# A change to a kernel

A Trainium2 kernel in raw Bass. Each change is traced through the code before it is run; then its result is given, and at the end why.

## The inputs

From the reference program:

~~~python
D_MODEL = 1024
BATCH = 1
SEQ = 256
DEPTH = 2
N_MEM = 256
N_MIXERS = 2
D_MIX = D_MODEL
ML_HEADS = 4
ML_HEAD_DIM = 192
ML_WIDTH = ML_HEADS * ML_HEAD_DIM
ML_CHUNK = 64
RG_WIDTH = 768
RG_BLOCKS = 8
RG_BLOCK_DIM = RG_WIDTH // RG_BLOCKS
RG_CONV = 4
RG_C = 8.0
XA_HEADS = 4
XA_HEAD_DIM = 64
XA_WIDTH = XA_HEADS * XA_HEAD_DIM
PEER_HEADS = 8
PEER_KEYS = 128
PEER_EXPERTS = PEER_KEYS * PEER_KEYS
PEER_HALF = 128
PEER_QDIM = 2 * PEER_HALF
PEER_TOPK = 16
PEER_TOK_BLOCK = 128
DN_ALPHA = (2 * DEPTH) ** 0.25
DN_BETA = (8 * DEPTH) ** -0.25
LN_EPS = 1e-5
N_A = (DEPTH + 1) // 2
N_B = DEPTH // 2
ML_IN = 4 * ML_WIDTH + 2 * ML_HEADS + XA_WIDTH
RG_IN = 2 * RG_WIDTH + XA_WIDTH
A_PATTERNS = ((128, 1), (512, 4), (2048, 16))
A_GROUPS = 3
A_HEADS = 8
A_HEAD_DIM = 64
A_WIDTH = A_HEADS * A_HEAD_DIM
A_BLOCK = 128
M_HEADS = 16
M_Q_LORA = 256
M_KV_LORA = 128
M_NOPE = 64
M_ROPE = 32
M_V = 64
M_WIDTH = M_HEADS * M_V
ROPE_THETA = 10000.0
Q_BLOCK = 128
REL_BUCKETS = 32
def setup_inputs(seed=0):
    out = dict(first_inputs(seed))
    for name, value in second_inputs(seed + 1).items():
        if name != "x":
            out[name + "_2"] = value
    return out
def setup_inputs(seed=0):
    import zlib
    import numpy as np
    out = dict(_drawn_inputs(seed))
    spreads = {}
    factors = {'mlstm_norm_g': 8.0,
     'rglru_conv_b': 7.681,
     'rglru_b_a': 8.0,
     'rglru_b_x': 8.0,
     'ln1_b': 3.42,
     'peer_w_q': 7.468,
     'peer_subkeys': 7.425,
     'peer_u': 8.0,
     'peer_v': 7.449,
     'ln2_b': 3.536,
     'b_ada_2': 8.0,
     'norm_g_2': 8.0,
     'q_norm_g_2': 8.0,
     'kv_norm_g_2': 8.0,
     'rel_bias_2': 3.685,
     'final_norm_g_2': 5.678}
    for name, (base, spread) in spreads.items():
        noise = np.random.default_rng([zlib.crc32(name.encode()), seed]).standard_normal(out[name].shape)
        drawn = base * np.exp(spread * noise) if base else spread * noise
        out[name] = __import__('jax').numpy.asarray(drawn.astype(out[name].dtype))
    for name, factor in factors.items():
        out[name] = (out[name] * factor).astype(out[name].dtype)
    return out
~~~

## The kernel

This version passes the check below. Parts that the changes do not touch are left out, as marked.

~~~python
from contextlib import contextmanager
import concourse.bass as bass
import numpy as np
from concourse import mybir
F32 = mybir.dt.float32
I32 = mybir.dt.int32
U32 = mybir.dt.uint32
ALU = mybir.AluOpType
ACT = mybir.ActivationFunctionType
AX = mybir.AxisListType
P = 128
T = 256
NT = T // P
D = 1024
KD = D // P
# ... lines 16 to 27 left out
XA_H, XA_D = 4, 64
XA_W = XA_H * XA_D
PE_H, PE_K, PE_TOP = 8, 128, 16
EXPERTS = PE_K * PE_K
DA_G, DA_H, DA_D = 3, 8, 64
# ... lines 33 to 42 left out
RING = 3
SLOT = KD * 512
# ... lines 45 to 54 left out
        self.sem = nc.alloc_semaphore(name)
# ... lines 56 to 60 left out
class Chain:
    def __init__(self, eng, sem):
        self.eng, self.sem, self.base, self.steps = eng, sem, 0, 0
# ... lines 64 to 68 left out
    def loop(self, count, per_turn):
        before = self.base + self.steps
        with self.eng.Fori(0, count) as i:
            self.base, self.steps = before + i * per_turn, 0
            yield i
            assert self.steps == per_turn, self.steps
        self.base, self.steps = before + count * per_turn, 0
class Run:
    def __init__(self, first, count, cols, pieces, ktiles):
        self.first, self.count, self.cols, self.pieces, self.ktiles = first, count, cols, pieces, ktiles
class Weights:
# ... lines 80 to 83 left out
    def add(self, parts, col0, cols, count):
        ktiles = sum(p[3] for p in parts)
        pieces = []
        if len(parts) == 1:
            w, row0, rows, k = parts[0]
            if k == 1:
                h = rows // 2
                pieces = [(w, row0 + i * h, h, 1, 0, i * h) for i in range(2)]
            else:
                h = k // 2
                pieces = [(w, row0, rows, h, 0, 0), (w, row0 + h * rows, rows, k - h, h, 0)]
        else:
            at = 0
            for w, row0, rows, k in parts:
                pieces.append((w, row0, rows, k, at, 0))
                at += k
        run = Run(self.total, count, cols, [(*p, col0) for p in pieces], ktiles)
        self.runs.append(run)
        self.total += count
        return run
def groups(eng, run, body):
    n, end = run.first, run.first + run.count
    while n < end and (n % RING or n < RING):
        body(n, n - run.first, n % RING, n // RING)
        n += 1
    turns = (end - n) // RING
    if turns >= 2:
        with eng.Fori(0, turns) as i:
            for s in range(RING):
                body(n + i * RING + s, (n - run.first) + i * RING + s, s, n // RING + i)
        n += turns * RING
    while n < end:
        body(n, n - run.first, n % RING, n // RING)
        n += 1
def program(nc, a, out, probe=None):
# ... lines 119 to 129 left out
    psum = nc.alloc_psum_tensor("psum", [P, 8, 512], F32)
# ... lines 131 to 137 left out
    ring = sb([P, RING, SLOT], name="ring")
    x = sb([P, NT, D], name="x")
    xT = sb([P, KD, T], name="xT")
    memT = sb([P, KD, T], name="memT")
    phase_start = place[0]
    second_start = phase_start - KD * T * 4
    weights = Weights(ring)
    landed = [sig(f"weights_landed_{s}") for s in range(RING)]
    half_done = [sig("products_half_0"), sig("products_half_1")]
    bank_read = [[sig(f"bank_{s}_{half}_read") for half in range(2)] for s in range(RING)]
# ... lines 148 to 157 left out
    summed = sig("token_tile_summed")
# ... lines 159 to 173 left out
    dotted = sig("dots_with_u")
    coefs = sig("coefficients_ready")
    added = sig("rows_of_v_added")
    staged_q = sig("queries_staged")
    key_scores = sig("key_scores_ready")
    key_scores_read = sig("key_scores_read")
    topk_step = nc.alloc_semaphore("topk_step")
    dve_chain_sem = nc.alloc_semaphore("vector_step")
    act_chain_sem = nc.alloc_semaphore("scalar_step")
    pool_chain_sem = nc.alloc_semaphore("pool_step")
    stages = []
    def stage(**engines):
        stages.append(engines)
# ... lines 187 to 199 stand in the diff
                        for k in range(run.ktiles):
                            act = operand(k)
                            rows = act.shape[0]
                            last = pe.matmul(bank(slot, half)[:, 0:run.cols], act[:, half * P:(half + 1) * P],
                                             w[0:rows, k, :], start=(k == 0), stop=(k == run.ktiles - 1))
                    elif kind == "row":
                        c = run.cols // 2
                        for k in range(run.ktiles):
                            last = pe.matmul(bank(slot, half)[0:1, 0:c], operand(k), w[:, k, half * c:(half + 1) * c],
                                             start=(k == 0), stop=(k == run.ktiles - 1))
                    else:
                        for h, at, c0, width in blocks:
                            if h != half:
                                continue
                            for k in range(run.ktiles):
                                last = pe.matmul(bank(slot, half)[0:width, at:at + T], w[:, k, c0:c0 + width],
                                                 operand(k), start=(k == 0), stop=(k == run.ktiles - 1))
                    last.then_inc(half_done[half].sem, 1)
            groups(pe, run, body)
    def read_out(eng, half, run, fn):
        def body(n, g, slot, turn):
            eng.wait_ge(half_done[half].sem, n + 1)
            fn(g, bank(slot, half)).then_inc(bank_read[slot][half].sem, 1)
        groups(eng, run, body)
    def read_both(eng, run, fn):
        def body(n, g, slot, turn):
            for half in range(2):
                eng.wait_ge(half_done[half].sem, n + 1)
                fn(g, half, bank(slot, half)).then_inc(bank_read[slot][half].sem, 1)
        groups(eng, run, body)
    def at(g, width):
        return bass.ds(g * width, width)
    def transpose_stage(pairs):
        base, base_out = moved.claim(len(pairs)), moved_out.claim(len(pairs))
        def tensor(pe):
            for j, (src, dst) in enumerate(pairs):
# ... lines 236 to 238 left out
                for t in range(NT):
                    last = pe.transpose(psum[0:rows, j % 8, t * P:(t + 1) * P], src(t), ident[:, :])
                last.then_inc(moved.sem, 1)
        def vector(dve):
            for j, (src, dst) in enumerate(pairs):
                dve.wait_ge(moved.sem, base + j + 1)
                dve.tensor_copy(dst, psum[0:dst.shape[0], j % 8, 0:T]).then_inc(moved_out.sem, 1)
# ... lines 246 to 308 left out
    def attention_stage(steps, scale, soft, prob, prob_t, small):
        n = len(steps)
        s0, b0, e0, t0, c0, o0, w0 = (q.claim(n) for q in (scored, biased, exped, turned, copied, attended, normed))
        def bank_s(j):
            return psum[:, 2 * (j % 2):2 * (j % 2) + 2, :].rearrange("p a b -> p (a b)")
        def bank_t(j):
            return psum[:, 4:6, :].rearrange("p a b -> p (a b)")
        def tensor(pe):
            def scores(j):
                if j >= 2:
                    pe.wait_ge(biased.sem, b0 + j - 1)
                for c, q, k in steps[j]["scores"]:
                    last = pe.matmul(bank_s(j)[:, c:c + k.shape[1]], q, k, start=True, stop=True)
                last.then_inc(scored.sem, 1)
            scores(0)
            for j in range(n):
                if j + 1 < n:
                    scores(j + 1)
# ... lines 327 to 330 left out
                for c in range(w // P):
                    last = pe.transpose(bank_t(j)[:, c * P:(c + 1) * P], prob[:, j % 2, c * P:(c + 1) * P], ident[:, :])
                last.then_inc(turned.sem, 1)
# ... lines 334 to 336 left out
                for c, val in enumerate(steps[j]["values"]):
                    last = pe.matmul(psum[:, 6 + j % 2, 0:val.shape[1]], prob_t[:, j % 2, c * P:(c + 1) * P], val,
                                     start=(c == 0), stop=(c == w // P - 1))
                last.then_inc(attended.sem, 1)
        def vector(dve):
            v = chains["vector"]
            def finish(j):
# ... lines 344 to 346 left out
                steps[j]["write"](dve, psum[:, 6 + j % 2, :], small[:, 2, j % 2:j % 2 + 1]).then_inc(normed.sem, 1)
# ... lines 348 to 360 left out
        def scalar(act):
            def copy(j):
                w = steps[j]["width"]
                act.wait_ge(turned.sem, t0 + j + 1)
                if j >= 2:
                    act.wait_ge(attended.sem, o0 + j - 1)
                act.copy(prob_t[:, j % 2, 0:w], bank_t(j)[:, 0:w]).then_inc(copied.sem, 1)
            for j in range(n):
# ... lines 369 to 375 left out
                if j >= 1:
                    copy(j - 1)
            copy(n - 1)
# ... lines 379 to 402 left out
    transpose_stage([(lambda t, c=c: x[:, t, c * P:(c + 1) * P], xT[:, c, :]) for c in range(KD)]
                    + [(lambda t, c=c: mem_tok[:, t, c * P:(c + 1) * P], memT[:, c, :]) for c in range(KD)])
    def x_transposes():
        transpose_stage([(lambda t, c=c: x[:, t, c * P:(c + 1) * P], xT[:, c, :]) for c in range(KD)])
# ... lines 407 to 428 left out
    def cross_attention(layer, xqT, kmT, vm, mix):
# ... lines 430 to 432 left out
        for h in range(XA_H):
            lo = XA_D * (h % 2)
            for t in range(NT):
                steps.append(dict(
                    scores=[(0, xqT[lo:lo + XA_D, h // 2, t * P:(t + 1) * P], kmT[lo:lo + XA_D, h // 2, :])],
# ... lines 438 to 442 left out
    def kv_jobs(layer, kmT, vm):
        w = a["xattn_w_kv"][layer]
        rk = weights.add([(w, 0, P, KD)], 0, XA_W, 1)
        rv = weights.add([(w, 0, P, KD)], XA_W, XA_W, 1)
        mem_k = lambda k: memT[:, k, :]
        jobs = [(rk, "features", mem_k, [(0, 0, 0, P), (1, 0, P, P)]), (rv, "tokens", mem_k, None)]
        def scalar(act):
            read_out(act, 0, rk, lambda g, b: act.copy(kmT[:, 0, :], b[:, 0:T]))
            read_out(act, 0, rv, lambda g, b: act.copy(vm[:, 0, :], b[:, 0:XA_W]))
        def vector(dve):
            read_out(dve, 1, rk, lambda g, b: dve.tensor_copy(kmT[:, 1, :], b[:, 0:T]))
            read_out(dve, 1, rv, lambda g, b: dve.tensor_copy(vm[:, 1, :], b[:, 0:XA_W]))
        return jobs, scalar, vector
    def residual_product(parts, cols, operand):
        run = weights.add(parts, 0, cols, D // cols)
        def tensor(pe):
            product(pe, [(run, "tokens", operand, None)])
        def vector(dve):
            read_both(dve, run, lambda g, t, b: dve.scalar_tensor_tensor(
# ... lines 462 to 464 left out
    def mlstm_layer(layer):
        place[0] = phase_start
        w = a["mlstm_w_in"][layer // 2]
# ... lines 468 to 483 left out
        bg = a["mlstm_b_gates"][layer // 2]
        need, load = load_params([
            (bi[:, :], column(bg[0:ML_H], ML_H)), (bf[:, :], column(bg[ML_H:2 * ML_H], ML_H)),
            (normg[:, :], row(a["mlstm_norm_g"][layer // 2], P, ML_W)),
            (gain[:, :], row(a["ln1_g"][layer], P, D)), (shift[:, :], row(a["ln1_b"][layer], P, D))])
        qk = weights.add([(w, 0, P, KD)], 0, 384, 4)
        rv = weights.add([(w, 0, P, KD)], 2 * ML_W, 384, 2)
        ro = weights.add([(w, 0, P, KD)], 3 * ML_W, 384, 2)
        rg = weights.add([(w, 0, P, KD)], 4 * ML_W, 2 * ML_H + XA_W, 1)
        kvj, kv_act, kv_dve = kv_jobs(layer, kmT, vm)
        x_k = lambda k: xT[:, k, :]
        def tensor(pe):
            product(pe, [
                (qk, "features", x_k, [(0, 0, 0, 96), (0, T, 96, 96), (1, 0, 192, 96), (1, T, 288, 96)]),
                (rv, "tokens", x_k, None), (ro, "tokens", x_k, None),
                (rg, "features", x_k, [(0, 0, 0, ML_H), (0, T, ML_H, ML_H), (1, 0, 8, P), (1, T, 8 + P, P)])] + kvj)
        def two(b, rows):
            return b[0:rows, :].rearrange("p (a t) -> p a t", a=2)
        def scalar(act):
            load(act)
            read_out(act, 0, qk, lambda g, b: act.copy(qkT[:, bass.ds(g * 4, 2), :], two(b, 96)))
            read_out(act, 0, rv, lambda g, b: act.copy(vext[:, 0, bass.ds(g * 2, 2), 0:ML_D],
                                                       b[:, 0:384].rearrange("p (h d) -> p h d", h=2)))
            read_out(act, 0, ro, lambda g, b: act.activation(so[:, 0, at(g, 384)], b[:, 0:384], ACT.Sigmoid))
# ... lines 508 to 511 left out
            read_out(act, 0, rg, gates)
            kv_act(act)
        def vector(dve):
            read_out(dve, 1, qk, lambda g, b: dve.tensor_copy(qkT[:, bass.ds(g * 4 + 2, 2), :], two(b, 96)))
            read_out(dve, 1, rv, lambda g, b: dve.tensor_copy(vext[:, 1, bass.ds(g * 2, 2), 0:ML_D],
                                                              b[:, 0:384].rearrange("p (h d) -> p h d", h=2)))
            read_out(dve, 1, ro, lambda g, b: dve.tensor_copy(so[:, 1, at(g, 384)], b[:, 0:384]))
            dve.memset(vext[:, :, :, ML_D:ML_D + 1], 1.0)
            read_out(dve, 1, rg, lambda g, b: dve.tensor_copy(xqT[:, :, :], two(b, P)))
# ... lines 521 to 550 left out
        def tensor(pe):
            for t in range(NT):
                pe.transpose(psum[:, t, 0:ML_H], am[:, t * P:(t + 1) * P], ident[0:ML_H, 0:ML_H])
                pe.transpose(psum[:, 2 + t, 0:ML_H], z2[:, t * P:(t + 1) * P], ident[0:ML_H, 0:ML_H])
            for h in range(ML_H):
                pe.matmul(psum[:, 4 + h // 2, (h % 2) * T:(h % 2) * T + T], head_rows[:, h, :], mrun[:, :],
                          start=True, stop=True)
        stage(tensor=tensor)
        def vector(dve):
            for t in range(NT):
                dve.tensor_copy(cols[:, t, 0, :], psum[:, t, 0:ML_H])
                dve.tensor_copy(cols[:, t, 1, :], psum[:, 2 + t, 0:ML_H])
# ... lines 563 to 566 left out
        def tensor(pe):
            for h in range(n):
                if h >= 2:
                    pe.wait_ge(normed.sem, w0 + h - 1)
                for s, off, width in spans:
                    for d in range(2):
                        last = pe.matmul(psum[:, h % 2, off:off + width], qkT[:, 8 + 2 * h + d, s * P:(s + 1) * P],
                                         qkT[:, 2 * h + d, s * P:T], start=(d == 0), stop=(d == 1))
                last.then_inc(scored.sem, 1)
        def vector(dve):
            v = chains["vector"]
            def exponents(h):
                for s, off, width in spans:
                    v(dve.scalar_tensor_tensor(
                        out=w_t[:, h % 2, off:off + width],
                        in0=psum[:, 4 + h // 2, (h % 2) * T + s * P:(h % 2) * T + T], scalar=cols[:, s, 0, h:h + 1],
# ... lines 583 to 585 left out
            for h in range(n):
# ... lines 587 to 591 left out
                for s, off, width in spans:
                    ins = dve.scalar_tensor_tensor(out=p_t[:, h, s, s * P:T], in0=psum[:, h % 2, off:off + width],
# ... lines 594 to 606 left out
        def tensor(pe):
            for j, (h, t) in enumerate(items2):
                for s in range(t + 1):
                    pe.matmul(psum[:, j, 0:ML_D + 1], p_t[:, h, s, t * P:(t + 1) * P], vext[:, s, h, :],
# ... lines 611 to 617 left out
        def vector(dve):
            v = chains["vector"]
            for j, (h, t) in enumerate(items2):
                v(dve.tensor_copy(num[:, t, h, :], psum[:, j, 0:ML_D + 1]))
# ... lines 622 to 645 left out
        cross_attention(layer, xqT, kmT, vm, mix)
        mixT = sb([P, KD, T], name="mixT")
        transpose_stage([(lambda t, c=c: mix[:, t, c * P:(c + 1) * P], mixT[:, c, :]) for c in range(KD)])
        residual_product([(a["w_out"][layer], 0, P, KD)], 512, lambda k: mixT[:, k, :])
        layer_norm_stage(gain, shift)
        x_transposes()
    def rglru_layer(layer):
        place[0] = phase_start
        j2 = layer // 2
# ... lines 655 to 669 left out
        need, load = load_params(
            [(cw[:, k, :], per_channel(a["rglru_conv_w"][j2, k])) for k in range(CONV)] + [
# ... lines 672 to 675 left out
                (gain[:, :], row(a["ln1_g"][layer], P, D)), (shift[:, :], row(a["ln1_b"][layer], P, D))])
        rgate = weights.add([(w, 0, P, KD)], 0, 384, 2)
        rxr = weights.add([(w, 0, P, KD)], RG_W, 384, 2)
        rxq = weights.add([(w, 0, P, KD)], 2 * RG_W, XA_W, 1)
        kvj, kv_act, kv_dve = kv_jobs(layer, kmT, vm)
        x_k = lambda k: xT[:, k, :]
        four = [(0, 0, 0, 96), (0, T, 96, 96), (1, 0, 192, 96), (1, T, 288, 96)]
        def tensor(pe):
            product(pe, [(rgate, "features", x_k, four), (rxr, "features", x_k, four),
                         (rxq, "features", x_k, [(0, 0, 0, P), (1, 0, P, P)])] + kvj)
        def two(b):
            return b[0:RG_B, :].rearrange("p (a t) -> p a t", a=2)
        def scalar(act):
            load(act)
            read_both(act, rgate, lambda g, h, b: act.activation(gate[:, bass.ds(g * 4 + 2 * h, 2), :], two(b), ACT.Gelu))
            read_out(act, 0, rxr, lambda g, b: act.copy(xr[:, bass.ds(g * 4, 2), CONV - 1:], two(b)))
            read_out(act, 0, rxq, lambda g, b: act.copy(xqT[:, 0, :], b[:, 0:T]))
            kv_act(act)
        def vector(dve):
            dve.memset(xr[:, :, 0:CONV - 1], 0.0)
            read_out(dve, 1, rxr, lambda g, b: dve.tensor_copy(xr[:, bass.ds(g * 4 + 2, 2), CONV - 1:], two(b)))
            read_out(dve, 1, rxq, lambda g, b: dve.tensor_copy(xqT[:, 1, :], b[:, 0:T]))
# ... lines 698 to 712 left out
        def tensor(pe):
            for m, wm in enumerate((wa, wx)):
                for g in range(RG_G):
                    pe.matmul(psum[0:RG_B, 4 * m + g // 2, (g % 2) * T:(g % 2) * T + T], wm[:, g, :], xc[:, g, :],
# ... lines 717 to 740 left out
        def scalar(act):
# ... lines 742 to 744 left out
            for g in range(RG_G):
                c(act.activation(r[:, g, :], psum[0:RG_B, g // 2, (g % 2) * T:(g % 2) * T + T], ACT.Sigmoid,
                                 bias=ba[:, g:g + 1]))
            for g in range(RG_G):
                ins = act.activation(i_g[:, g, :], psum[0:RG_B, 4 + g // 2, (g % 2) * T:(g % 2) * T + T], ACT.Sigmoid,
# ... lines 750 to 764 left out
        cross_attention(layer, xqT, kmT, vm, Shift())
        transpose_stage([(lambda t, c=c: mix[:, t, c * P:(c + 1) * P], haT[:, c, :]) for c in range(2)])
        residual_product([(a["w_out"][layer], 0, RG_B, RG_G), (a["w_out"][layer], RG_W, P, 2)], 256,
# ... lines 768 to 770 left out
    def peer(layer):
# ... lines 772 to 774 left out
        n = NT * PE_H
        gain, shift = sb([P, D], name="ln2_g"), sb([P, D], name="ln2_b")
        sk = sb([P, 2, P], name="subkeys")
        skT = sb([P, 2, P], name="subkeysT")
        qT = sb([P, NT, 2 * PE_H, P], name="peer_qT")
        ids = sb([P, n * K], U32, name="expert_ids")
        gw = sb([P, n * K], name="gate_weights")
        qs = sb([P, 2, P], name="q_staged")
# ... lines 783 to 786 left out
        scores = sb([P, 2 * P], name="key_scores")
        cand = sb([P, K, K], name="sums")
# ... lines 789 to 791 left out
        ab = sb([P, 2, K], U32, name="key_places")
        abf = sb([P, 2, K], name="key_places_f")
        hot = sb([P, K, K], name="one_hot")
        sel = sb([P, 2, K], name="chosen_keys")
        ge = sb([P, K], name="gate_exp")
        gkf, gki = sb([P, K], name="gate_turns"), sb([P, K], I32, name="gate_power")
        gsum = sb([P, 1], name="gate_sum")
        rows = sb([P, GATHER, 2 * D], name="expert_rows")
        products = sb([P, 2, D], name="products_with_u")
        idx = sb([P, 2, GATHER], U32, name="slot_ids")
        dots = sb([P, GATHER], name="dots")
        gel = sb([P, GATHER], name="gelu_dots")
        coef = sb([P, GATHER], name="coefs")
        diag = sb([P, GATHER, P], name="coefs_on_diagonal")
# ... lines 806 to 812 stand in the diff
        q0, k0, r0, i0 = staged_q.claim(n), key_scores.claim(n), key_scores_read.claim(n), routed.claim(n)
        a0, e0 = gates_reduced.claim(n), gates_exped.claim(n)
        g0 = [gathered[s].claim(16 * (slots // GATHER)) for s in range(GATHER)]
        dt0, cf0, ad0 = dotted.claim(slots), coefs.claim(slots // PAIR), added.claim(slots)
        sum0 = summed.claim(NT)
        base, base_out = moved.claim(1), moved_out.claim(1)
# ... lines 819 to 845 stand in the diff
                if not isinstance(m, int) or m >= 1:
                    pe.wait_ge(key_scores_read.sem, r0 + m)
                for s in range(2):
                    last = pe.matmul(scores_bank(m)[:, s * P:(s + 1) * P], qs[:, s, :], skT[:, s, :],
                                     start=True, stop=True)
                last.then_inc(key_scores.sem, 1)
            def zero_sum(t, start):
                for half in range(2):
                    last = pe.matmul(sums[t][half], zeros[:, 0:P], x[:, t, half * 512:(half + 1) * 512],
# ... lines 855 to 866 stand in the diff
                        pe.wait_ge(coefs.sem, cf0 + m * (K // PAIR) + s // PAIR + 1)
                    for half in range(2):
# ... lines 869 to 893 stand in the diff
            wide = lambda x2: x2.unsqueeze(2).to_broadcast([P, K, K])
# ... lines 895 to 901 stand in the diff
                    v(dve.match_replace(wk[:, s, :], sv[:, s, 0:8], sc, LOWEST))
                    v(dve.max(sv[:, s, 8:16], wk[:, s, :]))
                    v(dve.max_index(si[:, s, 0:8], sv[:, s, 0:8], sc))
                    v(dve.max_index(si[:, s, 8:16], sv[:, s, 8:16], wk[:, s, :]))
                dve.tensor_copy(sif[:, :, :], si[:, :, :]).then_inc(key_scores_read.sem, 1)
                v(dve.tensor_tensor(cand[:, :, :], wide(sv[:, 0, :]), tall(sv[:, 1, :]), ALU.add))
            def best_experts(v, m):
                v(dve.max(bv[:, 0:8], flat(cand[:, :, :])))
                v(dve.match_replace(flat(cleft[:, :, :]), bv[:, 0:8], flat(cand[:, :, :]), LOWEST))
                v(dve.max(bv[:, 8:16], flat(cleft[:, :, :])))
                v(dve.max_index(bidx[:, 0:8], bv[:, 0:8], flat(cand[:, :, :])))
                v(dve.max_index(bidx[:, 8:16], bv[:, 8:16], flat(cleft[:, :, :])))
                v(dve.tensor_scalar(ab[:, 0, :], bidx[:, :], 4, None, ALU.logical_shift_right))
                v(dve.tensor_scalar(ab[:, 1, :], bidx[:, :], K - 1, None, ALU.bitwise_and))
# ... lines 916 to 920 left out
                v(dve.tensor_scalar(sel[:, 0, :], sel[:, 0, :], float(PE_K), float(layer * EXPERTS), ALU.mult, ALU.add))
# ... lines 922 to 930 left out
            def dot(m, t, s):
                at_ = s % GATHER
                dve.wait_ge(gathered[at_].sem, g0[at_] + (m * turns + s // GATHER) * 16 + 16)
                if not isinstance(m, int) or m * K + s >= 2:
# ... lines 935 to 938 left out
            def body(m, t):
                dve.sem_clear(topk_step)
                v = Chain(dve, topk_step)
                if ahead(m, 1):
                    best_experts(v, m + 1)
                for s in range(GATHER):
                    dot(m, t, s)
                if ahead(m, 1):
                    gates(v, m + 1)
                if ahead(m, 2):
                    best_keys(v, m + 2)
                for s in range(GATHER, K):
                    dot(m, t, s)
            dve.wait_ge(params_in.sem, need)
            dve.wait_ge(moved.sem, base + 1)
            for s in range(2):
                ins = dve.tensor_copy(skT[:, s, :], psum[:, 6 + s, 0:P])
# ... lines 956 to 962 left out
            over_turns(body, lambda count: dve.Fori(0, count))
            v = chains["vector"]
            for t in range(NT):
                dve.wait_ge(summed.sem, sum0 + t + 1)
                for half in range(2):
                    xh = x[:, t, half * 512:(half + 1) * 512]
                    v(dve.scalar_tensor_tensor(out=xh, in0=xh, scalar=ALPHA, in1=sums[t][half],
                                               op0=ALU.mult, op1=ALU.add))
        def scalar(act):
            c_ = chains["scalar"]
            def stage_queries(m):
                if not isinstance(m, int) or m >= 1:
                    act.wait_ge(key_scores.sem, k0 + m)
                act.copy(qs[:, :, :], qT[:, :, :, :].rearrange("p t h n -> p (t h) n")[:, bass.ds(m * 2, 2), :])\
                    .then_inc(staged_q.sem, 1)
            def gate_exp(m):
# ... lines 979 to 986 stand in the diff
                    gate_exp(m + 1)
                for c in range(K // PAIR):
                    s = c * PAIR % GATHER
                    act.wait_ge(dotted.sem, dt0 + m * K + (c + 1) * PAIR)
                    c_(act.activation(gel[:, s:s + PAIR], dots[:, s:s + PAIR], ACT.Gelu))
                    for q in range(PAIR):
                        ins = act.activation(coef[:, s + q:s + q + 1], gel[:, s + q:s + q + 1], ACT.Copy,
                                             scale=gw[:, bass.ds(m * K + c * PAIR + q, 1)])
                    c_(ins)
                    for q in range(PAIR):
# ... lines 997 to 1007 stand in the diff
                for u in range(turns):
                    pool_.sem_clear(ids_staged)
                    if u == 0:
                        pool_.wait_ge(routed.sem, i0 + m + 1)
                    for s in range(GATHER):
                        if s % PAIR == 0:
                            if not isinstance(m, int) or m * turns + u >= 1:
                                pool_.wait_ge(added.sem, ad0 + (m * turns + u - 1) * GATHER + s + PAIR)
                            pool_.tensor_copy(idx[:, u, s:s + PAIR], ids[:, bass.ds(m * K + u * GATHER + s, PAIR)])\
                                .then_inc(ids_staged, 1)
                            pool_.wait_ge(ids_staged, s // PAIR + 1)
                        pool_.indirect_dma_start(
                            out=rows[:, s, :], out_offset=None, in_=table,
                            in_offset=bass.IndirectOffsetOnAxis(ap=idx[:, u, s:s + 1], axis=0))\
                            .then_inc(gathered[s].sem, 16)
            over_turns(body, lambda count: pool_.Fori(0, count))
# ... lines 1024 to 1027 left out
    def second_setup():
# ... lines 1029 to 1032 left out
        c_col = sb([P, KD], name="silu_c")
        keep.update(cosn=cosn, bias0=bias0, bias1=bias1, c_col=c_col)
# ... lines 1035 to 1046 left out
        cin = sb([P, KD], name="c_in")
# ... lines 1048 to 1068 left out
        def tensor(pe):
            wait(pe)
            for g in range(DA_G):
                pe.matmul(psum[0:DA_H, g, 0:SPAN], tab[:, g * DA_H:(g + 1) * DA_H], hot[:, :], start=True, stop=True)
# ... lines 1073 to 1075 left out
        def vector(dve):
            v = chains["vector"]
            for g in range(DA_G):
                v(dve.scalar_tensor_tensor(out=rows[:, g, :], in0=psum[0:DA_H, g, :], scalar=float(DA_D) ** 0.5,
# ... lines 1080 to 1113 left out
        def tensor(pe):
            for h in range(DA_H):
# ... lines 1116 to 1118 left out
                pe.matmul(psum[:, b, 0:DA_G * P], exchange[:, :], skew0[:, h, :], start=True, stop=True)
                pe.matmul(psum[:, b + 1, 0:512], exchange[:, :], skew1[:, h, 0:512], start=True, stop=True)
                pe.matmul(psum[:, b + 2, 0:DA_G * T - 512], exchange[:, :], skew1[:, h, 512:DA_G * T],
                          start=True, stop=True).then_inc(moved.sem, 1)
        def vector(dve):
            for h in range(DA_H):
                b = 4 * (h % 2)
                dve.wait_ge(moved.sem, m0 + h + 1)
                dve.tensor_copy(bias0[:, h, :, :].rearrange("p g k -> p (g k)"), psum[:, b, 0:DA_G * P])
                dve.tensor_copy(bias1[:, h, :, :].rearrange("p g k -> p (g k)"),
                                psum[:, b + 1:b + 3, :].rearrange("p a b -> p (a b)")[:, 0:DA_G * T])\
                    .then_inc(moved_out.sem, 1)
        stage(tensor=tensor, vector=vector)
    def second_layer(layer):
        w = a["w_in_2"][layer]
# ... lines 1134 to 1144 left out
        need, load = load_params([
            (normg[:, :], row(a["norm_g_2"][layer], P, D)),
            (bada[:, :], row(a["b_ada_2"][layer], 1, 3 * D))])
        rada = weights.add([(a["w_ada_2"][layer], 0, P, KD)], 0, 512, 6)
        def tensor(pe):
            product(pe, [(rada, "row", lambda k: keep["c_col"][:, k:k + 1], None)])
# ... lines 1151 to 1153 left out
        def vector(dve):
            dve.wait_ge(params_in.sem, need)
            read_both(dve, rada, lambda g, h, b: dve.tensor_tensor(
# ... lines 1157 to 1159 left out
        def tensor(pe):
            for c in range(6):
                pe.matmul(psum[:, c, :], ones[0:1, 0:P], modr[:, c * 512:(c + 1) * 512], start=True, stop=True)
        stage(tensor=tensor, vector=rv, scalar=rs)
        def vector(dve):
            v = chains["vector"]
            for c in range(2):
                v(dve.tensor_scalar(modb[:, 1, c * 512:(c + 1) * 512], psum[:, 2 + c, :], 1.0, None, ALU.add))
            for t in range(NT):
                v(dve.tensor_tensor(h_tok[:, t, :], h_tok[:, t, :], modb[:, 1, :], ALU.mult))
                for c in range(2):
                    v(dve.tensor_tensor(h_tok[:, t, c * 512:(c + 1) * 512], h_tok[:, t, c * 512:(c + 1) * 512],
                                        psum[:, c, :], ALU.add))
        def scalar(act):
            for c in range(2):
                act.copy(modb[:, 2, c * 512:(c + 1) * 512], psum[:, 4 + c, :])
        stage(vector=vector, scalar=scalar)
        transpose_stage([(lambda t, c=c: h_tok[:, t, c * P:(c + 1) * P], xT[:, c, :]) for c in range(KD)])
        place[0] = at_phase
        qT = sb([P, 12, T], name="da_qT")
# ... lines 1180 to 1184 left out
        rq = weights.add([(w, 0, P, KD)], 0, 512, 3)
        rk = weights.add([(w, 0, P, KD)], 1536, 512, 3)
        rv_ = weights.add([(w, 0, P, KD)], 3072, 512, 3)
        rz = weights.add([(w, 0, P, KD)], 4608, 512, 1)
        x_k = lambda k: xT[:, k, :]
        four = [(0, 0, 0, P), (0, T, P, P), (1, 0, 2 * P, P), (1, T, 3 * P, P)]
        def tensor(pe):
            product(pe, [(rq, "features", x_k, four), (rk, "features", x_k, four), (rv_, "tokens", x_k, None),
# ... lines 1193 to 1195 left out
        def scalar(act):
            for run, dst in ((rq, qT), (rk, kT)):
                read_out(act, 0, run, lambda g, b: act.copy(dst[:, bass.ds(g * 4, 2), :], two(b)))
            read_out(act, 0, rv_, lambda g, b: act.copy(vt[:, 0, at(g, 512)], b))
            read_both(act, rz, lambda g, t, b: act.activation(az[:, t, :], b, ACT.Silu))
        def vector(dve):
            for run, dst in ((rq, qT), (rk, kT)):
                read_out(dve, 1, run, lambda g, b: dve.tensor_copy(dst[:, bass.ds(g * 4 + 2, 2), :], two(b)))
            read_out(dve, 1, rv_, lambda g, b: dve.tensor_copy(vt[:, 1, at(g, 512)], b))
        stage(tensor=tensor, scalar=scalar, vector=vector)
        steps = []
        for h in range(DA_H):
            lo = DA_D * (h % 2)
            for t in range(NT):
                keys = (t + 1) * P
                blk = lambda g: g * 4 + h // 2
                steps.append(dict(
                    scores=[(g * keys, qT[lo:lo + DA_D, blk(g), t * P:(t + 1) * P], kT[lo:lo + DA_D, blk(g), 0:keys])
# ... lines 1214 to 1237 left out
        need_latent, load_latent = load_params([(qg[:, :], row(a["q_norm_g_2"][layer], P, LA_Q)),
                                  (kg[:, :], row(a["kv_norm_g_2"][layer], P, LA_KV))])
        rc = weights.add([(w, 0, P, KD)], 5120, 416, 1)
        rmz = weights.add([(w, 0, P, KD)], 5536, 512, 2)
        def tensor(pe):
            product(pe, [(rc, "tokens", x_k, None), (rmz, "tokens", x_k, None)])
        def scalar(act):
            load_latent(act)
            read_out(act, 0, rc, lambda g, b: act.copy(lat[:, 0, :], b[:, 0:416]))
            read_both(act, rmz, lambda g, t, b: act.activation(mz[:, t, at(g, 512)], b, ACT.Silu))
            act.wait_ge(params_in.sem, need_latent)
        def vector(dve):
            read_out(dve, 1, rc, lambda g, b: dve.tensor_copy(lat[:, 1, :], b[:, 0:416]))
# ... lines 1251 to 1278 left out
        ruq = weights.add([(a["w_uq_2"][layer], 0, P, 2)], 0, 384, 4)
        def tensor(pe):
            product(pe, [(ruq, "tokens", lambda k: latT[:, k, :], None)])
        def scalar(act):
            read_out(act, 0, ruq, lambda g, b: act.copy(
                qk[:, 0, bass.ds(g * 4, 4), :], b[:, 0:384].rearrange("p (h d) -> p h d", h=4)))
        def vector(dve):
            read_out(dve, 1, ruq, lambda g, b: dve.tensor_copy(
# ... lines 1287 to 1295 left out
        rukv = weights.add([(a["w_ukv_2"][layer], 0, P, 1)], 0, 512, 4)
        def tensor(pe):
            product(pe, [(rukv, "tokens", lambda k: latT[:, 2, :], None)])
        def split(copy, t):
            def fn(g, b):
                b4 = b.rearrange("p (h d) -> p h d", h=4)
                copy(qk[:, t, bass.ds(g * 4, 4), 0:LA_NOPE], b4[:, :, 0:LA_NOPE])
                return copy(vm[:, t, at(g, 256)].rearrange("p (h d) -> p h d", h=4), b4[:, :, LA_NOPE:])
            return fn
        def scalar(act):
            read_out(act, 0, rukv, split(act.copy, 0))
        def vector(dve):
            read_out(dve, 1, rukv, split(dve.tensor_copy, 1))
# ... lines 1309 to 1313 left out
        ymT = sb([P, KD, T], name="ymT")
# ... lines 1315 to 1318 left out
        for h in range(LA_H):
            for t in range(NT):
                keys = (t + 1) * P
                steps.append(dict(
                    scores=[(0, qkT[:, 0, h, t * P:(t + 1) * P], qkT[:, 1, h, 0:keys])],
# ... lines 1324 to 1329 left out
        transpose_stage([(lambda t, c=c: ym[:, t, c * P:(c + 1) * P], ymT[:, c, :]) for c in range(KD)])
        place[0] = merge_at
        mg = sb([P, NT, 2 * D], name="merge_gates")
        mT = sb([P, KD, T], name="mergedT")
        rm = weights.add([(w, 0, P, KD)], 6560, 512, 4)
        ra = weights.add([(a["w_out_a_2"][layer], 0, P, 4)], 0, 512, 2)
        rb = weights.add([(a["w_out_b_2"][layer], 0, P, KD)], 0, 512, 2)
        ro = weights.add([(a["w_o_2"][layer], 0, P, KD)], 0, 512, 2)
        def tensor(pe):
            product(pe, [(rm, "tokens", x_k, None)])
        def scalar(act):
            read_both(act, rm, lambda g, t, b: act.activation(mg[:, t, at(g, 512)], b, ACT.Sigmoid))
        stage(tensor=tensor, scalar=scalar)
        def tensor(pe):
            product(pe, [(ra, "tokens", lambda k: yaT[:, k, :], None), (rb, "tokens", lambda k: ymT[:, k, :], None)])
        def vector(dve):
            for run, off in ((ra, 0), (rb, D)):
                read_both(dve, run, lambda g, t, b: dve.tensor_tensor(
# ... lines 1348 to 1354 left out
        transpose_stage([(lambda t, c=c: mg[:, t, c * P:(c + 1) * P], mT[:, c, :]) for c in range(KD)])
        def tensor(pe):
            product(pe, [(ro, "tokens", lambda k: mT[:, k, :], None)])
        g2 = modb[:, 2, :]
        def vector(dve):
            read_both(dve, ro, lambda g, t, b: dve.tensor_tensor(
# ... lines 1361 to 1391 left out
    with nc.Block() as block:
        @block.sync
        def _(sp):
# ... lines 1395 to 1397 left out
            for run in weights.runs:
                def body(n, g, slot, turn, run=run):
                    view = weights.view(slot, run.ktiles, run.cols)
                    col = g * run.cols
                    if not isinstance(n, int):
                        col = sp.snap(col)
                        need = sp.snap(n - (RING - 1))
                        sp.wait_ge(half_done[1].sem, need)
                    elif n >= RING:
                        sp.wait_ge(half_done[1].sem, n - (RING - 1))
                    for w, row0, rows, k, k0, p0, col0 in run.pieces:
                        src = w[row0:row0 + rows * k, :].rearrange("(k p) c -> p k c", p=rows)
                        sp.dma_start(view[p0:p0 + rows, k0:k0 + k, :], src[:, :, bass.ds(col + col0, run.cols)])\
                            .then_inc(landed[slot].sem, 16)
                groups(sp, run, body)
# ... lines 1413 to 1464 left out
~~~

## The check

Each version is built for the chip and then run in the instruction-level simulator with its race detector on. The run must end, and the outputs must be finite and agree with the reference within bounds. A version can fail by a data race, a semaphore race, a deadlock, NaN or inf, wrong values, a read of memory that it has not written, or a refusal by the build. The simulator fills memory that was never written with NaN and refuses most reads of bytes that still belong to an earlier tile. The race detector takes semaphore waits and drains, with what follows from them, as order. Queue order serves between TensorE's matmuls and transposes, except in the row-tile case below; on another engine it does not order a compute instruction's write after an earlier compute instruction's read, whatever the distance. It also counts as data races, when nothing orders them, two engines on one PSUM bank and 32-partition quadrant, reads included; two matmuls from different row tiles of one tiling mode into one bank and quadrant; and two Pool instructions in which different Q7 cores both read or both write the same 16 partitions, the cores being counted from each operand's start partition. A wait on an engine's compute instruction covers its earlier compute instructions. Most reads of SBUF or PSUM bytes last written under another tensor's name are refused, padding included.

## Change 1, to the kernel above

~~~diff
--- before.py
+++ after.py
@@ -187,13 +187,13 @@
     chains = {}
     def bank(slot, half):
         return psum[:, 2 * slot + half, :]
-    def product(pe, jobs):
+    def product(pe, jobs, halves=(0, 1)):
         for run, kind, operand, blocks in jobs:
             def body(n, g, slot, turn, run=run, kind=kind, operand=operand, blocks=blocks):
                 w = weights.view(slot, run.ktiles, run.cols)
                 late = not isinstance(n, int) or n >= RING
                 pe.wait_ge(landed[slot].sem, (turn + 1) * 32)
-                for half in range(2):
+                for half in halves:
                     if late:
                         pe.wait_ge(bank_read[slot][half].sem, turn)
                     if kind == "tokens":
@@ -806,7 +806,7 @@
         need, load = load_params([
             (sk[:, :, :], a["peer_subkeys"][layer].rearrange("s k c -> k s c")),
             (gain[:, :], row(a["ln2_g"][layer], P, D)), (shift[:, :], row(a["ln2_b"][layer], P, D))])
-        rq = [weights.add([(a["peer_w_q"][layer], 0, P, KD)], c * 512, 512, 1) for c in range(4)]
+        rq = [weights.add([(a["peer_w_q"][layer], 0, P, KD)], c * 512, 512, 1) for c in range(PE_H // 2)]
         per_ring = GATHER // PAIR
         turns = K // GATHER
         slots = n * K
@@ -819,27 +819,27 @@
         slot_a, slot_b = rq[0].first % RING, rq[1].first % RING
         sums = [[psum[:, 6 + half, :] for half in range(2)], [bank(slot_a, half) for half in range(2)]]
         def scores_bank(m):
-            return bank(slot_a if isinstance(m, int) and m < 2 else slot_b, 0)
-        group_in = {1: 2, 3: 3}
+            return bank(slot_a if isinstance(m, int) and m < 2 else slot_b, 0)[:, 0:2 * P]
         def over_turns(body, loop):
-            for m in range(4):
+            for m in range(PE_H):
                 body(m, 0)
-            for t, first, end in ((0, 4, PE_H), (1, PE_H, n - 2)):
-                with loop(end - first) as i:
-                    body(i + first, t)
+            with loop(PE_H - 2) as i:
+                body(i + PE_H, 1)
             for m in (n - 2, n - 1):
                 body(m, 1)
         def ahead(m, k):
             return not isinstance(m, int) or m + k < n
-        def query_group(pe, c):
-            product(pe, [(rq[c], "features", lambda k: xT[:, k, :],
-                          [(0, 0, 0, P), (0, T, P, P), (1, 0, 2 * P, P), (1, T, 3 * P, P)])])
-        def read_queries(act, c):
-            read_both(act, rq[c], lambda g, h, b: act.copy(
-                qT[:, :, 4 * c + 2 * h:4 * c + 2 * h + 2, :].rearrange("p t a n -> p a t n"),
+        def makes_queries(m):
+            return isinstance(m, int) and m + 2 < PE_H
+        def head_queries(pe, h):
+            product(pe, [(rq[h // 2], "features", lambda k: xT[:, k, :],
+                          [(0, 0, 0, P), (0, T, P, P), (1, 0, 2 * P, P), (1, T, 3 * P, P)])], halves=(h % 2,))
+        def read_queries(act, h):
+            run, half = rq[h // 2], h % 2
+            read_out(act, half, run, lambda g, b: act.copy(
+                qT[:, :, 2 * h:2 * h + 2, :].rearrange("p t a n -> p a t n"),
                 b.rearrange("p (a t n) -> p a t n", a=2, t=NT)))
-            for half in range(2):
-                act.wait_ge(bank_read[rq[c].first % RING][half].sem, rq[c].first // RING + 1)
+            act.wait_ge(bank_read[run.first % RING][half].sem, run.first // RING + 1)
         def tensor(pe):
             def key_product(m):
                 pe.wait_ge(staged_q.sem, q0 + m + 1)
@@ -855,12 +855,14 @@
                                      start=start, stop=not start)
                 return last
             def body(m, t):
-                if isinstance(m, int) and m in group_in:
-                    query_group(pe, group_in[m])
+                if makes_queries(m):
+                    head_queries(pe, m + 2)
                 if ahead(m, 2):
                     key_product(m + 2)
                 if isinstance(m, int) and m == 0:
                     zero_sum(0, True)
+                if isinstance(m, int) and m == PE_H - 1:
+                    zero_sum(1, True)
                 for s in range(K):
                     at_ = s % GATHER
                     if at_ % PAIR == 0:
@@ -869,25 +871,18 @@
                         last = pe.matmul(sums[t][half], diag[:, at_, :],
                                          rows[:, at_, D + half * 512:D + (half + 1) * 512], start=False, stop=False)
                     last.then_inc(added.sem, 1)
-            query_group(pe, 0)
+                if isinstance(m, int) and m == PE_H - 1:
+                    zero_sum(0, False).then_inc(summed.sem, 1)
+            head_queries(pe, 0)
             pe.wait_ge(params_in.sem, need)
             for s in range(2):
                 last = pe.transpose(psum[:, 6 + s, 0:P], sk[:, s, :], ident[:, :])
             last.then_inc(moved.sem, 1)
             pe.wait_ge(moved_out.sem, base_out + 1)
             key_product(0)
+            head_queries(pe, 1)
             key_product(1)
-            query_group(pe, 1)
-            for m in range(4):
-                body(m, 0)
-            with pe.Fori(0, PE_H - 4) as i:
-                body(i + 4, 0)
-            zero_sum(0, False).then_inc(summed.sem, 1)
-            zero_sum(1, True)
-            with pe.Fori(0, PE_H - 2) as i:
-                body(i + PE_H, 1)
-            for m in (n - 2, n - 1):
-                body(m, 1)
+            over_turns(body, lambda count: pe.Fori(0, count))
             zero_sum(1, False).then_inc(summed.sem, 1)
         def vector(dve):
             flat = lambda x3: x3.rearrange("p a b -> p (a b)")
@@ -895,7 +890,7 @@
             tall = lambda x2: x2.unsqueeze(1).to_broadcast([P, K, K])
             def best_keys(v, m):
                 dve.wait_ge(key_scores.sem, k0 + m + 1)
-                v(dve.tensor_copy(scores[:, :], scores_bank(m)[:, 0:2 * P]))
+                v(dve.tensor_copy(scores[:, :], scores_bank(m)))
                 for s in range(2):
                     sc = scores[:, s * P:(s + 1) * P]
                     v(dve.max(sv[:, s, 0:8], sc))
@@ -979,8 +974,8 @@
                 act.wait_ge(gates_reduced.sem, a0 + m + 1)
                 exp_rest(act, c_, ge[:, :]).then_inc(gates_exped.sem, 1)
             def body(m, t):
-                if isinstance(m, int) and m in group_in:
-                    read_queries(act, group_in[m])
+                if makes_queries(m):
+                    read_queries(act, m + 2)
                 if ahead(m, 2):
                     stage_queries(m + 2)
                 if ahead(m, 1):
@@ -997,11 +992,10 @@
                         ins = act.activation(diag[:, s + q, :], ident[:, :], ACT.Copy, scale=coef[:, s + q:s + q + 1])
                     ins.then_inc(coefs.sem, 1)
             load(act)
-            read_queries(act, 0)
-            stage_queries(0)
-            stage_queries(1)
+            for h in range(2):
+                read_queries(act, h)
+                stage_queries(h)
             gate_exp(0)
-            read_queries(act, 1)
             over_turns(body, lambda count: c_.loop(count, 2 + 2 * (K // PAIR)))
         def pool(pool_):
             def body(m, t):
~~~

### Trace

1. The hunks in order.
- `product` gains `halves=(0, 1)`; other callers keep both halves.
- `rq` is counted by `PE_H // 2`, still 4 runs.
- `scores_bank` now returns `[:, 0:2 * P]`. `over_turns` unrolls m = 0..7 at t = 0, loops over 8..13 at t = 1, then runs 14 and 15. Queries are made per head: `head_queries` on TensorE, `read_queries` on ScalarE, touching `half_done`, `bank_read`, `landed`, `qT`.
- The TensorE body makes head m+2 and holds `zero_sum(1, True)` and `zero_sum(0, False)` at m = 7; the prologue makes heads 0 and 1 one at a time.
- `best_keys` copies `scores_bank(m)` whole.
- ScalarE body and prologue follow the per-head order.

2. Indices. Head h uses run `rq[h // 2]`, half `h % 2`. For h = 5, run 2 begins at column 1024 and half 1 takes blocks `(1, 0, 2 * P, P), (1, T, 3 * P, P)`, that is columns 1280 to 1535, which is 5 * 256. The old destination `4 * c + 2 * h` gives 4*2+2 = 10; the new `2 * h` gives 10. The bank view (a t n) is 2*2*128 = 512, the full bank. `stage_queries(m)` reads places 2m and 2m+1 of (t h): m = 5 gives 10, 11 at t = 0, and m = 13 gives 26 = 16+10 at t = 1. The indices agree.

3. Trips. The t = 0 part is m = 0..7, then `PE_H - 2` = 6 trips with i + 8 = 8..13, then 14 and 15, so 16 in all. `makes_queries` holds for m = 0..5, giving heads 2..7; 0 and 1 are in the prologue. A symbolic m fails `isinstance`, so no query work enters the loop. The ScalarE `c_.loop(count, 2 + 2 * (K // PAIR))` keeps its per-turn step count, because query reads and staging do not pass through `c_`.

4. Do the half counts still match? Let f be `rq[0].first`. Each run raises `half_done[0]` once and `half_done[1]` once, in head order 0, 1, 2, and so on. `read_out` waits for n + 1 on its half: head 0 waits f+1 on half 0, head 1 f+1 on half 1, head 6 f+4 on half 0. Only TensorE increments these. `bank_read[slot][half]` gains one per run and half, and ScalarE's wait is `run.first // RING + 1`, the turn plus one. Counts agree.

5. Can the weight ring be overwritten while its second half is still to be multiplied? The load of run n waits `half_done[1].sem` for n - 2. For `rq[3]`, n = f+3 and the slot is that of `rq[0]`: the wait is f+1, reached when head 1 ends. Head 0 is earlier on the same queue; the Trainium skill states that matmuls start and complete in program order. The second `landed` wait for the same run asks for the same (turn+1)*32, and no later load can raise that semaphore before head 1 has finished. Loads for the following phase, n = f+4 onward, wait on half 1 of `rq[1]` onward, so those also come after both heads.

6. Banks, with slots a, b, c, a for the four runs.
- Head 0 writes bank a0. `key_product(0)` also writes a0, after `staged_q` q0+1; ScalarE stages only after its `bank_read` wait, so the read of a0 is over.
- Head 1 writes a1 while VectorE may read a0: another bank.
- `key_product(1)` writes a0 after `key_scores_read` r0+1, whose increment sits on the `sif` copy after the chained scores copy.
- Body 0: head 2 writes b0, ScalarE reads it, then `key_product(2)` writes b0 after `staged_q` q0+3 and r0+2. Body 1: head 3 writes b1 while VectorE may read b0.
- Bodies 2 and 3: heads 4 and 5 write c0 and c1, used by nothing else here.
- Body 4: head 6 writes a0. The suspicion is VectorE's read of scores 1 there. The r0+2 wait in body 0 already covers it, and the `bank_read` wait covers ScalarE's read of head 0.
- Body 5: head 7 writes a1, after ScalarE's read of head 1.

7. `zero_sum(1, True)` is moved to the front of body 7's products and writes a0 and a1, last used by heads 6 and 7. Does TensorE know ScalarE has read them? `key_product(7)`, in body 5, waits `staged_q` q0+8, and ScalarE reaches that increment after waiting for its read of head 7, with the read of head 6 earlier. So the write is ordered. Scores from m = 8 on stay in b0.

8. Accumulation. `zero_sum(0, True)` opens banks 6 and 7 in body 0, after the subkey transposes were read (`moved_out`). Opening a0 and a1 while 6 and 7 are still open clears only the written bank's bits, as the Trainium skill says of a zero region. Products of bodies 0..7 use `sums[0]` and the rest `sums[1]`. The closing call for t = 0 comes after the s loop of body 7 and the one for t = 1 at the end; VectorE waits sum0+1 then sum0+2 after its own loop, and `x` is rewritten only then, so the reads of `x` by `zero_sum` are safe.

9. Is there a cycle in the prologue? ScalarE: read 0, stage 0, read 1, stage 1 (needs k0+1). TensorE: head 0, transposes, wait for VectorE's subkey copies, `key_product(0)` (needs stage 0), head 1, `key_product(1)` (needs stage 1 and r0+1). `gate_exp(0)` is behind stage 1, which needs only `key_product(0)` and head 1, neither of which needs gates. VectorE's prologue calls at 956-962 are left out; any that begin with keys 0 are served.

10. A cycle in body m? ScalarE's read of head m+2 needs TensorE's body m, whose previous body needs `coefs` from ScalarE's body m-1, already issued. `stage_queries(m+2)` needs k0+m+2, from `key_product(m+1)` in body m-1. `key_product(m+2)` needs r0+m+2, from keys m+1 in VectorE's body m-1 (for m = 0, its prologue). Every edge points backward.

11. Read after write on ScalarE: `qT` for a head is written, then the `bank_read` wait on that copy's own increment precedes the staging read. Heads for t = 1 are complete before m = 8 is staged in body 6. `qs` is reused only after `key_scores` k0+m. No new operand has an unusual partition start or memory, and no tensor is added.

12. Forecast: no failing place was found. The riskiest new access is the write of heads 6 and 7 and then `zero_sum(1, True)` into slot a, which held scores 0 and 1; `pe.wait_ge(key_scores_read.sem, r0 + m)` at m = 2 and the `staged_q` wait at m = 7 close it. A pass is expected, with small doubt from the omitted VectorE prologue.

Verdict before the run: it passes the check (chance of passing: 90 in 100).

### Result

The version passed the check.

## Why change 1 passed

A near version failed with a data race:

~~~text
PsumBankConflict: PSUM bank conflict (core 0): DVE READ(psum) and the earlier PE WRITE(psum) both use PSUM bank 0, partitions 0-31, and nothing orders them: the earlier instruction is PE instruction #474 and engine DVE is only synchronized with PE instructions through #466.
Prior Instruction I-1270 :  PE Matmult out=[dt.float32@psum_set:[[4096, 128], [1, 256]]] in=[dt.float32@xT_10_58_set+1792:[[2048, 128], [1, 256]], dt.float32@ring_8_56_set+1792:[[12288, 128], [1, 128]]] start_tensor_calc=False stop_tensor_calc=True tile_size=(128, 128) tile_position=(0, 0)  update:S[products_half_0]++1
[cut]
~~~

From that version to this one (the hunks that bear on the fault; 2 others are left out):

~~~diff
--- before.py
+++ after.py
@@ -807,5 +807,5 @@
             (sk[:, :, :], a["peer_subkeys"][layer].rearrange("s k c -> k s c")),
             (gain[:, :], row(a["ln2_g"][layer], P, D)), (shift[:, :], row(a["ln2_b"][layer], P, D))])
-        rq = [weights.add([(a["peer_w_q"][layer], 0, P, KD)], h * 2 * P, 2 * P, 1) for h in range(PE_H)]
+        rq = [weights.add([(a["peer_w_q"][layer], 0, P, KD)], c * 512, 512, 1) for c in range(PE_H // 2)]
         per_ring = GATHER // PAIR
         turns = K // GATHER
@@ -817,6 +817,8 @@
         sum0 = summed.claim(NT)
         base, base_out = moved.claim(1), moved_out.claim(1)
-        sums = [[psum[:, 6 + half, :] for half in range(2)], [psum[:, 2 + half, :] for half in range(2)]]
-        scores_bank = psum[:, 0, 2 * P:4 * P]
+        slot_a, slot_b = rq[0].first % RING, rq[1].first % RING
+        sums = [[psum[:, 6 + half, :] for half in range(2)], [bank(slot_a, half) for half in range(2)]]
+        def scores_bank(m):
+            return bank(slot_a if isinstance(m, int) and m < 2 else slot_b, 0)[:, 0:2 * P]
         def over_turns(body, loop):
             for m in range(PE_H):
@@ -831,10 +833,12 @@
             return isinstance(m, int) and m + 2 < PE_H
         def head_queries(pe, h):
-            product(pe, [(rq[h], "features", lambda k: xT[:, k, :], [(0, 0, 0, P), (1, 0, P, P)])])
+            product(pe, [(rq[h // 2], "features", lambda k: xT[:, k, :],
+                          [(0, 0, 0, P), (0, T, P, P), (1, 0, 2 * P, P), (1, T, 3 * P, P)])], halves=(h % 2,))
         def read_queries(act, h):
-            read_both(act, rq[h], lambda g, half, b: act.copy(
-                qT[:, :, 2 * h + half, :], b[:, 0:T].rearrange("p (t n) -> p t n", t=NT)))
-            for half in range(2):
-                act.wait_ge(bank_read[rq[h].first % RING][half].sem, rq[h].first // RING + 1)
+            run, half = rq[h // 2], h % 2
+            read_out(act, half, run, lambda g, b: act.copy(
+                qT[:, :, 2 * h:2 * h + 2, :].rearrange("p t a n -> p a t n"),
+                b.rearrange("p (a t n) -> p a t n", a=2, t=NT)))
+            act.wait_ge(bank_read[run.first % RING][half].sem, run.first // RING + 1)
         def tensor(pe):
             def key_product(m):
@@ -843,5 +847,5 @@
                     pe.wait_ge(key_scores_read.sem, r0 + m)
                 for s in range(2):
-                    last = pe.matmul(scores_bank[:, s * P:(s + 1) * P], qs[:, s, :], skT[:, s, :],
+                    last = pe.matmul(scores_bank(m)[:, s * P:(s + 1) * P], qs[:, s, :], skT[:, s, :],
                                      start=True, stop=True)
                 last.then_inc(key_scores.sem, 1)
@@ -887,5 +891,5 @@
             def best_keys(v, m):
                 dve.wait_ge(key_scores.sem, k0 + m + 1)
-                v(dve.tensor_copy(scores[:, :], scores_bank[:, 0:2 * P]))
+                v(dve.tensor_copy(scores[:, :], scores_bank(m)))
                 for s in range(2):
                     sc = scores[:, s * P:(s + 1) * P]
~~~

The easiest place to break is a query product written into the bank from which VectorE reads key scores. The rule comes from the message and the Trainium skill's PSUM page: two engines on one bank and quadrant need an order, even at disjoint columns.

The near version fixed the scores at `psum[:, 0, 2 * P:4 * P]`, while eight 256-column runs rotated through all three slots. The named Matmult updates `products_half_0` and its ring offset, 1792 = 7 * 256, lies in slot 0: a query product into bank 0. VectorE was synchronized only through #466, not #474. The VectorE read is not printed in full; it is likely the scores copy.

Here four 512-column runs use slots a, b, c, a, and `scores_bank(m)` follows them: a0 for m < 2, b0 afterwards. Head 1 writes a1, head 3 b1, heads 4 and 5 c0 and c1, so none meets a pending score read. Head 2 writes b0 before any scores go there. Head 6 returns to a0 in body 4, but `key_product(2)` in body 0 has already passed `pe.wait_ge(key_scores_read.sem, r0 + m)` with r0 + 2, after both score reads of a0. `zero_sum(1, True)` follows the `staged_q` wait for head 7, which covers ScalarE's reads of a0 and a1.

On a chip. No chip run of this version is shown, and a pass in the simulator leaves that open.

The trace in hindsight. The forecast was right. Step 6 decided it, by following slots a, b, c, a and placing the r0+2 wait before head 6; step 7 closed `zero_sum(1, True)`. The recounts hold: columns 1280 to 1535 for head 5, 8 + 6 + 2 = 16 bodies, f+4 for head 6, q0+8 before body 7. Steps 8, 9 and 10 leaned on VectorE's prologue, which is printed only in part: the subkey copies are shown, but their `moved_out` increment and the first `best_keys` calls are not; the pass settles that it serves them in the simulator.

To carry over. When products rotating through PSUM slots share banks with another result, list which bank each product writes and find the wait that puts the other engine's last read of that bank before it; disjoint columns do not help.
